# A change to a kernel

A Trainium2 kernel in raw Bass. Each change is traced through the code before it is run; then its result is given, and at the end why.

## The inputs

From the reference program:

~~~python
D_MODEL = 1024
BATCH = 1
SEQ = 256
DEPTH = 2
CONV_CH = D_MODEL // 2
CONV_WIDTH = 31
NSA_HEADS = 8
NSA_KV_HEADS = 2
HEAD_DIM = (D_MODEL // 2) // NSA_HEADS
CMP_BLOCK = 32
CMP_STRIDE = 16
CMP_HIDDEN = 256
SEL_BLOCK = 64
SEL_TOP_N = 16
WINDOW = 512
Q_BLOCK = 128
FORCE_SCORE = 1e4
SHORT_CONV_WIDTH = 3
MEM_LEN = 256
XA_HEADS = 4
XA_HEAD_DIM = D_MODEL // XA_HEADS
N_GROUPS = 4
EXPERTS_PER_GROUP = 8
N_EXPERTS = N_GROUPS * EXPERTS_PER_GROUP
EXPERT_HIDDEN = D_MODEL // 2
EXPERT_TOP_K = 2
DISPATCH_ROWS = 256
DN_ALPHA = (2 * DEPTH) ** 0.25
DN_BETA = (8 * DEPTH) ** -0.25
LN_EPS = 1e-5
NEG_INF = -1e30
KV_COLS = NSA_KV_HEADS * HEAD_DIM
EVEN_SPLIT_SIZES = (CONV_CH, CONV_CH, NSA_HEADS * HEAD_DIM, KV_COLS, KV_COLS, KV_COLS, KV_COLS, KV_COLS, KV_COLS, 3 * NSA_HEADS)
EVEN_IN_COLS = sum(EVEN_SPLIT_SIZES)
kernel_name = 'hybrid_conformer_nsa_shortconv_hmoe'
~~~

The reference program's inputs, by name, type and shape:

~~~text
x: float32 [1, 256, 1024]
mem: float32 [1, 256, 1024]
mem_wk: float32 [1024, 1024]
mem_wv: float32 [1024, 1024]
ev_w_in: float32 [1, 1024, 2328]
ev_conv_w: float32 [1, 31, 512]
ev_conv_b: float32 [1, 512]
ev_cnorm_g: float32 [1, 512]
ev_cnorm_b: float32 [1, 512]
ev_cmp_pe_k: float32 [1, 32, 64]
ev_cmp_w1_k: float32 [1, 2048, 256]
ev_cmp_w2_k: float32 [1, 256, 64]
ev_cmp_pe_v: float32 [1, 32, 64]
ev_cmp_w1_v: float32 [1, 2048, 256]
ev_cmp_w2_v: float32 [1, 256, 64]
ev_w_out: float32 [1, 1024, 1024]
od_w_in: float32 [1, 1024, 3072]
od_conv_w: float32 [1, 3, 1024]
od_w_out: float32 [1, 1024, 1024]
ln_mix_g: float32 [2, 1024]
ln_mix_b: float32 [2, 1024]
xa_wq: float32 [2, 1024, 1024]
xa_wo: float32 [2, 1024, 1024]
ln_xa_g: float32 [2, 1024]
ln_xa_b: float32 [2, 1024]
moe_wg: float32 [2, 1024, 4]
moe_bg: float32 [2, 4]
moe_we: float32 [2, 1024, 4, 8]
moe_be: float32 [2, 4, 8]
moe_w1: float32 [2, 32, 1024, 512]
moe_w3: float32 [2, 32, 1024, 512]
moe_w2: float32 [2, 32, 512, 1024]
ln_ffn_g: float32 [2, 1024]
ln_ffn_b: float32 [2, 1024]
~~~

## The kernel

This version passes the check below. Parts that the changes do not touch are left out, as marked.

~~~python
# ... lines 1 to 3 stand in the diff
F32 = mybir.dt.float32
BF16 = mybir.dt.bfloat16
U32 = mybir.dt.uint32
I32 = mybir.dt.int32
ACT = mybir.ActivationFunctionType
ALU = mybir.AluOpType
AX = mybir.AxisListType.X
P = 128
D = 1024
S = 256
TT = S // P
KC = D // P
DEPTH = 2
CONV_CH = D // 2
CC = CONV_CH // P
TAPS = 31
PAD = TAPS - 1
# ... lines 21 to 23 left out
NCMP = (S - 32) // CMP_STRIDE + 1
XH = 4
NG = 4
EPG = 8
NE = NG * EPG
CAP = 32
# ... lines 30 to 37 stand in the diff
GELU_A = 0.044715
GELU_B = 0.7978845608028654
LN_COUNT = 3 * DEPTH
C_CB, C_CG, C_CN, C_OD, C_PK, C_PV, C_ALL = 0, 4, 8, 12, 36, 52, 68
class Steps:
    def __init__(self, eng, sem):
        self.eng, self.sem, self.n = eng, sem, 0
    def mark(self, ins):
        ins.then_inc(self.sem, 1)
        self.n += 1
        return self.n
    def wait(self, n=None):
        self.eng.wait_ge(self.sem, self.n if n is None else n)
    def do(self, ins):
        self.mark(ins)
        self.wait()
def program(nc, T, out):
    ctx = ExitStack()
    with ctx:
        def sb(name, shape, dt=F32):
            return ctx.enter_context(nc.sbuf_tensor(name, shape, dt))
# ... lines 59 to 80 stand in the diff
        pcT = sb("pcT", [16, 2, S])
        k_cmpT = sb("k_cmpT", [P, 2, 16])
        v_cmp = sb("v_cmp", [16, 2, HD])
# ... lines 84 to 87 left out
        scr = sb("scr", [P, 2, S])
        ident = sb("ident", [P, P])
        tri = sb("tri", [P, P])
        ones = sb("ones", [P, P])
        onesc = sb("onesc", [P, P])
        causal = sb("causal", [P, P])
        causal16 = sb("causal16", [P, P], BF16)
        ident16 = sb("ident16", [P, P], BF16)
        cmask = sb("cmask", [P, TT, 16])
# ... lines 97 to 107 stand in the diff
        wr = sb("wr", [P, DEPTH, KC, NG + NE])
        rbias = sb("rbias", [P, DEPTH, NG + NE])
        lg = sb("lg", [P, TT, NG + NE])
# ... lines 111 to 116 left out
        etmp = sb("etmp", [P, TT, NG, EPG])
        e01 = sb("e01", [P, 2, TT, EPG])
        rs = sb("rs", [P, 8, TT])
# ... lines 120 to 128 stand in the diff
            for names, sizes in shapes:
                n = 1
                for x_ in sizes:
                    n *= x_
                v_ = flat[:, at:at + n]
                at += n
                if len(sizes) > 1:
# ... lines 136 to 159 stand in the diff
        x_loaded = sem("x_loaded")
        mem_loaded = sem("mem_loaded")
        rows_loaded = sem("rows_loaded")
# ... lines 163 to 193 left out
        xT_half = sem("xT_half")
        gexp_in = sem("gexp_in")
        gexp = sem("gexp")
# ... lines 197 to 205 stand in the diff
                self.hid_done = sem(f"{name}_hid_done")
                self.tanh_done = sem(f"{name}_tanh_done")
                self.glu_done = sem(f"{name}_glu_done")
                self.hidden_ready = sem(f"{name}_hidden_ready")
                self.hidT_ready = sem(f"{name}_hidT_ready")
                self.comb_done = sem(f"{name}_comb_done")
                self.comb_ready = sem(f"{name}_comb_ready")
                self.y_done = sem(f"{name}_y_done")
                self.y_ready = sem(f"{name}_y_ready")
                self.scattered = sem(f"{name}_scattered")
                self.disp_built = sem(f"{name}_disp_built")
# ... lines 217 to 230 stand in the diff
        def claim(pe, key, bank=None):
            b = rotation[0] if bank is None else bank
            if bank is None:
                rotation[0] = (b + 1) % 8
            if fills[b]:
                pe.wait_ge(bank_drained[b], fills[b])
# ... lines 237 to 239 left out
        def filled(ins, key):
            ins.then_inc(bank_filled[bank_of[key][0]], 1)
        def wait_filled(eng, key):
            b, n = bank_of[key]
            eng.wait_ge(bank_filled[b], n)
            return banks[b]
        def drained(ins, key):
            ins.then_inc(bank_drained[bank_of[key][0]], 1)
# ... lines 248 to 268 stand in the diff
                slot_last[s] = (weights_used, len(order))
                sp.dma_start(dst_view(ring[:, s, :]), src).then_inc(loaded[s], 16)
            def load_cols(key, w, c0, n=512):
# ... lines 272 to 276 left out
            sp.dma_start(x[:, :, :], T["x"][0].rearrange("(t p) d -> p t d", p=P)).then_inc(x_loaded, 16)
            load_cols("av", T["ev_w_in"][0], 0)
            load_cols("ag", T["ev_w_in"][0], 512)
            sp.dma_start(rows1[0:TAPS * CC, :], T["ev_conv_w"][0].rearrange("j (c p) -> (j c) p", p=P)).then_inc(rows_loaded, 16)
            for c, n in ((C_CB, "ev_conv_b"), (C_CG, "ev_cnorm_g"), (C_CN, "ev_cnorm_b")):
                sp.dma_start(rows2[c:c + CC, :], T[n][0].rearrange("(c p) -> c p", p=P)).then_inc(rows_loaded, 16)
            sp.dma_start(rows2[C_OD:C_OD + 24, :], T["od_conv_w"][0].rearrange("j (c p) -> (j c) p", p=P)).then_inc(rows_loaded, 16)
            for c, n in ((C_PK, "ev_cmp_pe_k"), (C_PV, "ev_cmp_pe_v")):
                sp.dma_start(rows2[c:c + 16, :], T[n][0].rearrange("(j l) d -> j (l d)", l=2)).then_inc(rows_loaded, 16)
            sp.dma_start(gb[:, :, :], T["mem"][0].rearrange("(t p) d -> p t d", p=P)).then_inc(mem_loaded, 16)
# ... lines 287 to 290 left out
            load_cols("mk1", T["mem_wk"], 512)
            for b, n in enumerate(("ev_cmp_w1_k", "ev_cmp_w1_v")):
                load(f"c{b}", lambda r: r.rearrange("p (j n) -> p j n", j=16),
# ... lines 294 to 303 stand in the diff
                    load_out("wo_mix0b", T["ev_w_out"][0], 512)
                else:
                    for h in range(2):
                        for part, c0 in (("c", D), ("h", 2 * D), ("b", 0)):
                            load_cols(f"od_{part}{h}", T["od_w_in"][0], c0 + 512 * h)
                    load_out("wo_mix1a", T["od_w_out"][0], 0)
                    load_out("wo_mix1b", T["od_w_out"][0], 512)
                for h in range(2):
# ... lines 312 to 342 stand in the diff
            sp.wait_ge(stored, 16 * TT)
        @block.tensor
        def _(pe):
            mm = nc.tensor.matmul
            used = [0]
            def release(ins, key):
                assert order[used[0]] == key, (order[used[0]], key)
                used[0] += 1
                ins.then_inc(weights_used, 1)
            def keep_warm(ps, n):
                for _ in range(n):
                    mm(ps[:, :], zero16[:, 0:P], zero16[:, :], start=True, stop=True)
            def transposed(key, src):
                for t in range(TT):
                    for h in range(2):
                        ps = claim(pe, (key, t, h))
                        if key[0] == "n" and h == 0:
                            if t == 1 or key[1] % 3 == 2:
                                keep_warm(ps, (20, 10)[t])
                            pe.wait_ge(n_ready, 2 * key[1] + t + 1)
# ... lines 363 to 580 left out
            for L in range(DEPTH):
# ... lines 582 to 646 left out
                    xattend(h)
                    if h > 0:
                        xweigh(h - 1)
# ... lines 650 to 655 stand in the diff
                for t in range(TT):
                    for h in range(2):
                        wait_drained(pe, (("n", 3 * L + 1), t, h))
# ... lines 659 to 666 left out
                ps = claim(pe, ("pos", L))
                keep_warm(ps, 15)
# ... lines 669 to 683 stand in the diff
                        for q in range(Q):
                            w = D // Q
# ... lines 686 to 692 stand in the diff
                                     start=(k == 0), stop=(k == KC - 1))
                    ins.then_inc((fam.w1_used, fam.hid_done)[m], 1)
                def turn(fam, dg):
                    for t in range(TT):
# ... lines 697 to 703 stand in the diff
                            ins = mm(bY[qs[q], 0:n], hidT[:, c, :], w[:, c, q * n:(q + 1) * n], start=(c == 0), stop=(c == 3))
                    ins.then_inc(fam.y_done, 1)
                def scatter(fam, cb, yy):
                    for t in range(TT):
                        for q in range(Q):
                            n = D // Q
# ... lines 710 to 768 stand in the diff
                if L + 1 < DEPTH:
                    transposed(("n", 3 * L + 2), x)
        def gain_bias(eng, ops, st, i, t):
            eng.wait_ge(gb_loaded, 32 * (i + 1))
            if i < LN_COUNT - 1:
                for h in range(2):
                    wait_filled(eng, (("n", i), t, h))
            else:
                eng.wait_ge(n_ready, 2 * i + t + 1)
            st.do(ops.tensor_tensor(x[:, t, :], x[:, t, :], gb[:, 0, :], ALU.mult))
            ops.tensor_tensor(x[:, t, :], x[:, t, :], gb[:, 1, :], ALU.add).then_inc(x_ready[t], 1)
        def norm_dve(st, v, i):
            if i == 0:
                v.wait_ge(small_loaded, 16 * 12)
            def stats(t):
                if i:
                    v.wait_ge(x_ready[t], i)
                for h in range(2):
# ... lines 787 to 797 left out
                    else:
                        key = ("f", i, t, h)
# ... lines 800 to 809 left out
            def to_xT(t):
# ... lines 811 to 813 left out
                pv = ps[:, :].rearrange("p (k s) -> p k s", k=4)
# ... lines 815 to 838 left out
        def _(v):
            st = Steps(v, dve_step)
            tt, ts, stt, cp = nc.vector.tensor_tensor, nc.vector.tensor_scalar, nc.vector.scalar_tensor_tensor, nc.vector.tensor_copy
# ... lines 842 to 872 left out
            base = st.n
# ... lines 874 to 928 left out
            for r in range(2):
                ps = wait_filled(v, ("sc", r))
                for t in range(TT):
                    sv = ps[:, t * 64:(t + 1) * 64].rearrange("p (c n) -> p c n", n=16)[:, :, 0:NCMP]
                    pv = pc[:, t, :, :].rearrange("p (c r) n -> p r c n", r=2)[:, r, :, 0:NCMP]
# ... lines 934 to 964 left out
            def soft_out(h, t):
# ... lines 966 to 971 left out
                pv = prob[:, h % 2, t, 0:2 * n].rearrange("p (b k) -> p b k", b=2)
# ... lines 973 to 985 left out
            for L in range(DEPTH):
# ... lines 987 to 1005 left out
                def x_out(h):
# ... lines 1007 to 1010 left out
                    pv = prob[:, h % 2, :, 0:S]
                    tt(pv, pv, s2.unsqueeze(2).to_broadcast([P, 2, S]), ALU.mult).then_inc(prob_ready, 1)
                x_in(0)
                for h in range(XH):
# ... lines 1015 to 1018 left out
                    drained(cp(probT[:, h % 2, 0, :, :], ps[:, :].rearrange("p (m s) -> p m s", m=2)), ("xp", L, h))
# ... lines 1020 to 1022 left out
                drained(tt(lg[:, :, :], ps[:, 0:128].rearrange("p (t n) -> p t n", t=TT)[:, :, 0:NG + NE],
# ... lines 1024 to 1031 left out
                st.mark(ts(rs[:, 0, :], top[:, :, 0, 0], -1.0, None, ALU.mult))
                st.wait()
                cp(topf[:, :, 0, :], topi[:, :, 0, :]).then_inc(gexp_in, 1)
# ... lines 1035 to 1040 stand in the diff
                st.wait()
                for t in range(TT):
                    st.mark(nc.vector.tensor_reduce(esel[:, t, :], etmp[:, t, :, :].rearrange("p g e -> p e g"), AX, ALU.add))
# ... lines 1044 to 1050 left out
                tt(rs[:, 2, :], top[:, :, 1, 1], top[:, :, 1, 0], ALU.subtract).then_inc(eexp_in, 1)
# ... lines 1052 to 1058 left out
                for t in range(TT):
                    ins = tt(mk[:, t, :, :], ohg[:, t, :].unsqueeze(2).to_broadcast([P, NG, EPG]),
                             esel[:, t, :].unsqueeze(1).to_broadcast([P, NG, EPG]), ALU.mult)
# ... lines 1062 to 1075 stand in the diff
                    stt(out=glu, in0=th, scalar=1.0, in1=banks[5][:, 0:P], op0=ALU.add, op1=ALU.mult).then_inc(fam.glu_done, 1)
                def glu_out(fam):
# ... lines 1078 to 1090 stand in the diff
                st.do(tt(rs[:, 4, :], rs[:, 4, :], rs[:, 1, :], ALU.mult))
                st.do(nc.vector.reciprocal(rs[:, 4, :], rs[:, 4, :]))
                st.do(tt(rs[:, 5, :], rs[:, 4, :], rs[:, 3, :], ALU.mult))
# ... lines 1094 to 1096 left out
                v.wait_ge(mask_ready, L + 1)
                st.do(tt(esel[:, :, :], e01[:, 0, :, :], e01[:, 1, :, :], ALU.add))
                for t in range(TT):
# ... lines 1100 to 1170 stand in the diff
            st = Steps(a, act_step)
            act, cp = nc.scalar.activation, nc.scalar.copy
            for t in range(TT):
                ps = wait_filled(a, (("x",), t, 0))
                drained(cp(xT[:, 0:4, t * P:(t + 1) * P], ps[:, :].rearrange("p (k s) -> p k s", k=4)), (("x",), t, 0))
            for c in range(CC):
# ... lines 1177 to 1179 left out
                act(scr[:, c % 2, :], ps[:, S:2 * S], ACT.Tanh, scale=0.5).then_inc(sig_ready, 1)
            for t in range(TT):
                ps = wait_filled(a, (("mem",), t, 0))
                drained(cp(memT[:, 0:4, t * P:(t + 1) * P], ps[:, :].rearrange("p (k s) -> p k s", k=4)), (("mem",), t, 0))
            a.wait_ge(consts_ready, 2)
            cp(causal16[:, :], causal[:, :])
            cp(ident16[:, :], ident[:, :]).then_inc(masks16_ready, 1)
            for j in range(2):
                ps = wait_filled(a, ("q", j))
                drained(nc.scalar.mul(qT[:, 2 * j:2 * j + 2, :], ps[:, :].rearrange("p (c s) -> p c s", c=2), HD ** -0.5), ("q", j))
            ps = wait_filled(a, ("z",))
            zp = ps[:, :].rearrange("p (b s) -> p b s", b=2)
            for g in range(2):
                gg = slice(g * HD, (g + 1) * HD)
                cp(z[0:HD, :, g, :], zp[gg, :, :]).then_inc(z_ready, 1)
# ... lines 1195 to 1257 left out
            for L in range(DEPTH):
# ... lines 1259 to 1278 left out
                def evac_xo(h):
                    ps = wait_filled(a, ("xo", L, h))
                    drained(cp(oT[:, 2 * h:2 * h + 2, :], ps[:, :].rearrange("p (c s) -> p c s", c=2)), ("xo", L, h))
# ... lines 1282 to 1297 left out
                def first_half(fam, n1):
                    a.wait_ge(fam.w1_used, n1)
                    act(th, banks[5][:, 0:P], ACT.Tanh, scale=0.5).then_inc(fam.tanh_done, 1)
                def second_half(fam, n1, cb, yy):
                    a.wait_ge(fam.comb_done, n1)
# ... lines 1303 to 1324 stand in the diff
        def _(g):
            st = Steps(g, pool_step)
            ms, sel = nc.gpsimd.memset, nc.gpsimd.affine_select
            st.do(ms(ident[:, :], 0.0))
            sel(out=ident[:, :], in_=ident[:, :], compare_op=ALU.not_equal, fill=1.0, base=0,
                pattern=[[-1, P]], channel_multiplier=1).then_inc(consts_ready, 1)
# ... lines 1331 to 1338 left out
            for m in range(2):
                for s, n in enumerate(("ln_mix", "ln_xa", "ln_ffn")):
                    dst = lngT[:, :, m, :].rearrange("p (l s) k -> p s l k", s=3)[:, s, :, :]
                    g.dma_start(dst, T[f"{n}_{'gb'[m]}"].rearrange("l (p k) -> p l k", k=KC)).then_inc(small_loaded, 16)
            g.dma_start(rbias[:, :, 0:NG], T["moe_bg"].unsqueeze(0).to_broadcast([P, DEPTH, NG])).then_inc(bias_loaded, 16)
            g.dma_start(rbias[:, :, NG:NG + NE], T["moe_be"].rearrange("l g e -> l (g e)").unsqueeze(0).to_broadcast([P, DEPTH, NE])).then_inc(bias_loaded, 16)
            ms(ones[:, :], 1.0)
# ... lines 1346 to 1354 stand in the diff
            st.do(ms(cbias[:, :, :], 0.0))
            sel(out=tri[:, :], in_=tri[:, :], compare_op=ALU.is_gt, fill=0.0, base=0, pattern=[[1, P]], channel_multiplier=-1)
            sel(out=causal[:, :], in_=causal[:, :], compare_op=ALU.is_ge, fill=NEG, base=0, pattern=[[-1, P]], channel_multiplier=1)
            pat = [[P, TT], [-CMP_STRIDE, 16]]
            sel(out=cmask[:, :, :], in_=cmask[:, :, :], compare_op=ALU.is_ge, fill=0.0, base=-31, pattern=pat, channel_multiplier=1)
            sel(out=cbias[:, :, :], in_=cbias[:, :, :], compare_op=ALU.is_ge, fill=NEG, base=-31, pattern=pat, channel_multiplier=1).then_inc(consts_ready, 1)
            def load_gb(i):
                n = ("ln_mix", "ln_xa", "ln_ffn")[i % 3]
                for m in range(2):
                    g.dma_start(gb[:, m, :], T[f"{n}_{'gb'[m]}"][i // 3:i // 3 + 1, :].to_broadcast([P, D])).then_inc(gb_loaded, 16)
# ... lines 1365 to 1396 left out
~~~

## The check

Each version is built for the chip and then run in the instruction-level simulator with its race detector on. The run must end, and the outputs must be finite and agree with the reference within bounds. A version can fail by a data race, a semaphore race, a deadlock, NaN or inf, wrong values, a read of memory that it has not written, or a refusal by the build. The simulator fills memory that was never written with NaN and refuses most reads of bytes that still belong to an earlier tile.

## Change 1, to the kernel above

~~~diff
--- before.py
+++ after.py
@@ -1,3 +1,4 @@
+import math
 from contextlib import ExitStack
 import concourse.bass as bass
 from concourse import mybir
@@ -30,8 +31,10 @@
 Q = 4
 ROUNDS = S // CAP
 RING = 6
-SETS = RING // 3
-TURNS = NE // SETS
+SLOTS = 9
+SETS = 3
+TURNS = (NE + SETS - 1) // SETS
+UNITS = NE + TT * S // CAP
 ALPHA = (2 * DEPTH) ** 0.25
 EPS = 1e-5
 NEG = -1e30
@@ -59,22 +62,27 @@
         def sem(name):
             return ctx.enter_context(nc.semaphore(name))
         ring = sb("ring", [P, RING, 4096])
+        extra = []
+        def views(name, *shapes):
+            sizes = [math.prod(d) for d in shapes]
+            region = sb(name, [P, max(4096, sum(sizes))])
+            extra.append(region)
+            found, at = [], 0
+            for dims, n in zip(shapes, sizes):
+                names = " ".join("abcd"[:len(dims)])
+                found.append(region[:, at:at + n].rearrange(f"p ({names}) -> p {names}", **dict(zip("abcd", dims))))
+                at += n
+            return found
+        qT, aT, kT, blocks = views("slot6", (CC, S), (CC, PAD + S), (2, 2 * S), (2, 16, 2, 16))
+        prob, probT = views("slot7", (2, 2, 2 * S), (2, 2, TT, S))
         x = sb("x", [P, TT, D])
         xT = sb("xT", [P, KC, S])
-        memT = sb("memT", [P, KC, S])
+        memT, oT = views("slot8", (KC, S), (KC, S))
         qxT = memT
-        oT = sb("oT", [P, KC, S])
         mem_kT = sb("mem_kT", [P, KC, S])
         mem_v = sb("mem_v", [P, TT, D])
         gb = sb("gb", [P, 2, D])
-        qT = sb("qT", [P, CC, S])
-        aT = sb("aT", [P, CC, PAD + S])
-        kT = sb("kT", [P, 2, 2 * S])
-        xgT = kT[:, :, :].rearrange("p a b -> p (a b)")[:, 0:KC * CAP].rearrange("p (k s) -> p k s", k=KC)
-        blocks = sb("blocks", [P, 2, 16, 2, 16])
         v_sb = sb("v_sb", [P, TT, 2, P])
-        prob = sb("prob", [P, 2, 2, 2 * S])
-        probT = sb("probT", [P, 2, 2, TT, S])
         z = prob[:, 0:1, :, :].rearrange("p o a (b s) -> p (o a) b s", b=2)
         ghid, gtmp = probT[0:64, 0, 0, 0, :], probT[0:64, 0, 0, 1, :]
         pc = sb("pc", [P, TT, HEADS, 16])
@@ -97,11 +105,11 @@
         cbias = sb("cbias", [P, TT, 16])
         zero16 = sb("zero16", [P, 512], BF16)
         half = sb("half", [P, TT])
-        iota = sb("iota", [P, CAP])
+        iota = sb("iota", [P, S + 1])
         eps = sb("eps", [P, 1])
-        round_caps = sb("round_caps", [P, ROUNDS - 1])
-        rows1 = sb("rows1", [P, P])
-        rows2 = sb("rows2", [C_ALL, P])
+        round_caps = sb("round_caps", [P, ROUNDS])
+        u = sb("u", [P, S])
+        rows1, rows2 = u[:, 0:P], u[0:C_ALL, P:2 * P]
         cw = sb("cw", [P, TAPS * CC])
         cols = sb("cols", [P, C_ALL])
         lngT = sb("lngT", [P, LN_COUNT, 2, KC])
@@ -120,9 +128,9 @@
         mask = sb("mask", [P, TT, NE])
         place = sb("place", [P, TT, NE])
         gate = sb("gate", [P, TT, NE])
-        counts = sb("counts", [P, 4, NE])
-        rounds = sb("rounds", [P, NE, 2], I32)
-        shifted = sb("shifted", [P, TT, 1])
+        beyond = sb("beyond", [NE, ROUNDS])
+        units_of = sb("units_of", [NE, 1])
+        units = sb("units", [1, DEPTH, 2, NE + 1], I32)
         def carve(t, shapes):
             flat = t[:].rearrange({3: "p a b -> p (a b)", 4: "p a b c -> p (a b c)", 5: "p a b c d -> p (a b c d)"}[len(t.shape)])
             at, found = 0, []
@@ -136,24 +144,20 @@
                     v_ = v_.rearrange(f"p ({names}) -> p {names}", **dict(zip(names.split(), sizes)))
                 found.append(v_)
             return found
-        hid, hidT, th, glu = carve(probT, [("n", (P,)), ("c s", (4, CAP)), ("n", (P,)), ("n", (P,))])
-        y, comb, disp, dispg = carve(prob, [
+        xgT, hid, hidT, th, glu, y, comb, disp, dispg = carve(xT, [
+            ("k s", (KC, CAP)),
+            ("n", (P,)), ("c s", (4, CAP)), ("n", (P,)), ("n", (P,)),
             ("n", (D // Q,)),
             ("n", (S,)),
             ("t s", (TT, CAP)),
             ("t q s", (TT, Q, CAP))])
-        more_disp, more_dispg = carve(blocks, [("t s", (TT, CAP)), ("t q s", (TT, Q, CAP))])
-        (more_xgT,) = carve(qT, [("k s", (KC, CAP))])
-        (more_y,) = carve(aT, [("n", (D // Q,))])
-        more_comb = scr[:, 0, :]
-        u = sb("u", [P, S])
         bn = sb("bn", [P, TT, 2, 6])
         mv = sb("mv", [P, TT, 2])
         rstd = sb("rstd", [P, TT, 1])
         esum = sb("esum", [P, TT, NG])
         vare = sb("vare", [P, TT, 1])
         banks = [ctx.enter_context(nc.psum_tensor(f"bank{i}", [P, 512], F32)) for i in range(8)]
-        loaded = [sem(f"loaded{i}") for i in range(RING)]
+        loaded = [sem(f"loaded{i}") for i in range(SLOTS)]
         weights_used = sem("weights_used")
         bank_filled = [sem(f"bank_filled{i}") for i in range(8)]
         bank_drained = [sem(f"bank_drained{i}") for i in range(8)]
@@ -197,9 +201,11 @@
         eexp_in = sem("eexp_in")
         eexp = sem("eexp")
         mask_ready = sem("mask_ready")
-        rounds_ready = sem("rounds_ready")
-        held_over = sem("held_over")
-        shift_done = [sem(f"shift_done{L}") for L in range(DEPTH)]
+        xa_done = sem("xa_done")
+        counted = sem("counted")
+        units_of_ready = sem("units_of_ready")
+        first_ready = sem("first_ready")
+        units_ready = sem("units_ready")
         class Family:
             def __init__(self, name):
                 self.w1_used = sem(f"{name}_w1_used")
@@ -217,14 +223,15 @@
                 self.disp_gated = sem(f"{name}_disp_gated")
                 self.gather_done = sem(f"{name}_gather_done")
                 self.gathered = sem(f"{name}_gathered")
-        main = Family("first")
-        over = [Family(f"more{L}") for L in range(DEPTH)]
-        slot_of, slot_uses, slot_last = {}, [0] * RING, [None] * RING
+        families = [Family(f"moe{L}") for L in range(DEPTH)]
+        slot_of, slot_uses, slot_last = {}, [0] * SLOTS, [None] * SLOTS
         order = []
         bank_of, fills, rotation = {}, [0] * 8, [0]
-        moe_base = []
+        moe_base, moe_slots = [], []
+        def slot_ap(s):
+            return ring[:, s, :] if s < RING else extra[s - RING][:, 0:4096]
         def slot(key):
-            return ring[:, slot_of[key][0], :]
+            return slot_ap(slot_of[key][0])
         def wait_loaded(eng, key):
             s, n = slot_of[key]
             eng.wait_ge(loaded[s], 16 * n)
@@ -248,21 +255,28 @@
         def wait_drained(eng, key):
             b, n = bank_of[key]
             eng.wait_ge(bank_drained[b], n)
-        def load_rounds(eng, e):
-            at_ = rounds[0:1, bass.ds(e, 1), :] if not isinstance(e, int) else rounds[0:1, e:e + 1, :]
-            n = eng.value_load(at_[:, 0, 0:1], min_val=0, max_val=ROUNDS - 1)
-            before = eng.value_load(at_[:, 0, 1:2], min_val=0, max_val=TT * S // CAP)
-            return n, before
+        def load_units(eng, L, e):
+            at_ = bass.ds(e, 1) if not isinstance(e, int) else slice(e, e + 1)
+            m = eng.value_load(units[0:1, L, 0, at_], min_val=0, max_val=ROUNDS)
+            first = eng.value_load(units[0:1, L, 1, at_], min_val=0, max_val=UNITS - 1)
+            return m, first
         block = ctx.enter_context(nc.Block())
         @block.sync
         def _(sp):
             at = [0]
+            def wait_free(s):
+                last = slot_last[s]
+                if last is None:
+                    return
+                if len(last) == 2:
+                    sp.wait_ge(last[0], last[1])
+                else:
+                    m, first = load_units(sp, last[1], last[2])
+                    sp.wait_ge(last[0], first + m)
             def load(key, dst_view, src):
                 s = at[0] % RING
                 at[0] += 1
-                last = slot_last[s]
-                if last is not None:
-                    sp.wait_ge(last[0], last[1])
+                wait_free(s)
                 slot_uses[s] += 1
                 slot_of[key] = (s, slot_uses[s])
                 order.append(key)
@@ -294,10 +308,10 @@
                      T[n][0].rearrange("(j p) n -> p j n", p=P))
             load_cols("mv0", T["mem_wv"], 0)
             load_cols("mv1", T["mem_wv"], 512)
-            PARTS = (("moe_w1", "w1_used"), ("moe_w3", "hid_done"), ("moe_w2", "y_done"))
-            def expert_weights(name, L, i, j):
-                w = T[name][L].rearrange("(i j) a b -> i j a b", j=SETS)[i, j]
-                return w.rearrange("(p k) n -> p (k n)", p=P)
+            PARTS = ("moe_w1", "moe_w3", "moe_w2")
+            def expert_weights(name, L, e):
+                at_ = bass.ds(e, 1) if not isinstance(e, int) else slice(e, e + 1)
+                return T[name][L][at_].rearrange("o (p k) n -> p (o k n)", p=P)
             for L in range(DEPTH):
                 if L == 0:
                     load_out("wo_mix0a", T["ev_w_out"][0], 0)
@@ -312,31 +326,38 @@
                     load_cols(f"xq{L}{h}", T["xa_wq"][L], 512 * h)
                 for h in range(2):
                     load_out(f"xo{L}{'ab'[h]}", T["xa_wo"][L], 512 * h)
-                for s in range(RING):
-                    if slot_last[s] is not None:
-                        sp.wait_ge(slot_last[s][0], slot_last[s][1])
-                    sp.dma_start(ring[:, s, :], expert_weights(PARTS[s % 3][0], L, 0, s // 3)).then_inc(loaded[s], 16)
+                free = [(at[0] + k) % RING for k in range(RING)]
+                slots = ((free[0], free[1], 6), (free[2], free[3], 7), (free[4], free[5], 8))
+                moe_slots.append(slots)
                 moe_base.append(list(slot_uses))
-                sp.wait_ge(rounds_ready, L + 1)
-                e0 = L * NE
-                with sp.Fori(1, TURNS) as i:
+                slot_last[6] = (weights_used, order.index(f"wo_mix{L}b") + 1)
+                slot_last[7] = (xa_done, L + 1)
+                slot_last[8] = (weights_used, order.index(f"xo{L}b") + 1)
+                for j in range(SETS):
+                    for m_ in range(3):
+                        s = slots[j][m_]
+                        wait_free(s)
+                        sp.dma_start(slot_ap(s), expert_weights(PARTS[m_], L, j)).then_inc(loaded[s], 16)
+                fam = families[L]
+                used_up = (fam.w1_used, fam.hid_done, fam.y_done)
+                def next_expert(e, j):
+                    m, first = load_units(sp, L, e)
+                    for m_ in range(3):
+                        s = slots[j][m_]
+                        sp.wait_ge(used_up[m_], first + m)
+                        sp.dma_start(slot_ap(s), expert_weights(PARTS[m_], L, e + SETS)).then_inc(loaded[s], 16)
+                sp.wait_ge(units_ready, L + 1)
+                with sp.Fori(0, TURNS - 2) as i:
                     for j in range(SETS):
-                        n, before = load_rounds(sp, i * SETS + (j - SETS))
-                        for m in range(3):
-                            with sp.If(n > 0):
-                                sp.wait_ge((over[L].w1_used, over[L].hid_done, over[L].y_done)[m], before + n)
-                                sp.sem_inc(held_over, 1)
-                            sp.wait_ge((main.w1_used, main.hid_done, main.y_done)[m], i * SETS + (e0 + j - SETS + 1))
-                            sp.dma_start(ring[:, 3 * j + m, :], expert_weights(PARTS[m][0], L, i, j)).then_inc(loaded[3 * j + m], 16)
-                for j in range(SETS):
-                    n, before = load_rounds(sp, NE - SETS + j)
-                    with sp.If(n > 0):
-                        sp.wait_ge(over[L].scattered, before + n)
-                        sp.sem_inc(held_over, 1)
-                for s in range(RING):
-                    slot_uses[s] += TURNS
-                    slot_last[s] = ((main.w1_used, main.hid_done, main.y_done)[s % 3], e0 + NE - SETS + s // 3 + 1)
-                at[0] = 0
+                        next_expert(i * SETS + j, j)
+                for e in range((TURNS - 2) * SETS, NE - SETS):
+                    next_expert(e, e % SETS)
+                for e in range(NE - SETS, NE):
+                    for m_ in range(3):
+                        s = slots[e % SETS][m_]
+                        slot_uses[s] += e // SETS + 1
+                        slot_last[s] = (used_up[m_], L, e)
+                at[0] = slots[(NE - SETS) % SETS][0]
             for t in reversed(range(TT)):
                 sp.wait_ge(x_ready[t], LN_COUNT)
                 sp.dma_start(out[0, t * P:(t + 1) * P, :], x[:, t, :]).then_inc(stored, 16)
@@ -650,6 +671,7 @@
                 xweigh(XH - 1)
                 for h in range(XH):
                     wait_drained(pe, ("xo", L, h))
+                pe.nop().then_inc(xa_done, 1)
                 out_projection(f"xo{L}", 3 * L + 1)
                 transposed(("n", 3 * L + 1), x)
                 ps = claim(pe, ("lg", L))
@@ -669,15 +691,17 @@
                 pe.wait_ge(mask_ready, L + 1)
                 mm(ps[:, 0:NE], tri[:, :], mask[:, 0, :], start=True, stop=True)
                 mm(ps[:, NE:2 * NE], tri[:, :], mask[:, 1, :], start=True, stop=False)
-                mm(ps[:, NE:2 * NE], ones[:, :], mask[:, 0, :], start=False, stop=True)
-                mm(ps[:, 64:64 + NE], ones[:, :], mask[:, 0, :], start=True, stop=False)
-                filled(mm(ps[:, 64:64 + NE], ones[:, :], mask[:, 1, :], start=False, stop=True), ("pos", L))
+                filled(mm(ps[:, NE:2 * NE], ones[:, :], mask[:, 0, :], start=False, stop=True), ("pos", L))
+                bX, b1, b3, bY = banks[4:8]
                 pe.wait_ge(bank_drained[7], fills[7])
-                keep_warm(banks[7], 6)
-                for b in range(4, 7):
+                for t in range(TT):
+                    ins = mm(bY[0:NE, 0:ROUNDS], mask[:, t, :], ones[:, 0:ROUNDS], start=(t == 0), stop=(t == TT - 1))
+                ins.then_inc(counted, 1)
+                for b in (5, 6):
                     pe.wait_ge(bank_drained[b], fills[b])
+                keep_warm(banks[6], 4)
+                pe.wait_ge(bank_drained[4], fills[4])
                 rotation[0] = 4
-                bX, b1, b3, bY = banks[4:8]
                 qs = [slice(q * CAP, (q + 1) * CAP) for q in range(Q)]
                 def gather(fam, d):
                     for t in range(TT):
@@ -686,7 +710,7 @@
                             ins = mm(bX[qs[q], 0:w], d[:, t, :], x[:, t, q * w:(q + 1) * w], start=(t == 0), stop=(t == TT - 1))
                     ins.then_inc(fam.gather_done, 1)
                 def hidden(fam, m, slot_, xg):
-                    w = ring[:, slot_, :].rearrange("p (k n) -> p k n", k=KC)
+                    w = slot_ap(slot_).rearrange("p (k n) -> p k n", k=KC)
                     for k in range(KC):
                         for q in range(Q):
                             ins = mm((b1, b3)[m][qs[q], 0:P], xg[:, k, :], w[:, k, q * P:(q + 1) * P],
@@ -697,7 +721,7 @@
                         ins = nc.tensor.transpose(bY[:, S + t * P:S + (t + 1) * P], dg[:, t, :, :].rearrange("p q s -> p (q s)"), ident[:, :])
                     ins.then_inc(fam.comb_done, 1)
                 def results(fam, slot_):
-                    w = ring[:, slot_, :].rearrange("p (c n) -> p c n", c=4)
+                    w = slot_ap(slot_).rearrange("p (c n) -> p c n", c=4)
                     n = D // Q
                     for c in range(4):
                         for q in range(Q):
@@ -710,59 +734,43 @@
                             ins = mm(acc[q][:, t * n:(t + 1) * n], cb[qs[q], t * P:(t + 1) * P], yy[qs[q], :],
                                      start=False, stop=False, skip_group_check=True)
                     ins.then_inc(fam.scattered, 1)
-                e0 = L * NE
+                fam = families[L]
                 for t in range(TT):
                     pe.wait_ge(x_ready[t], 3 * L + 2)
-                pe.wait_ge(main.disp_built, e0 + 1)
-                gather(main, disp)
-                def expert(i, j, last):
-                    e = i * SETS + j
-                    n1 = i * SETS + (e0 + j + 1)
-                    ready = [(i + (moe_base[L][3 * j + m] + 1)) * 16 for m in range(3)]
-                    pe.wait_ge(main.gathered, n1)
-                    pe.wait_ge(loaded[3 * j], ready[0])
-                    hidden(main, 0, 3 * j, xgT)
-                    pe.wait_ge(loaded[3 * j + 1], ready[1])
-                    hidden(main, 1, 3 * j + 1, xgT)
-                    pe.wait_ge(main.disp_gated, n1)
-                    turn(main, dispg)
-                    if not last:
-                        pe.wait_ge(main.disp_built, n1 + 1)
-                        gather(main, disp)
-                    pe.wait_ge(loaded[3 * j + 2], ready[2])
-                    pe.wait_ge(main.comb_ready, n1)
-                    pe.wait_ge(main.hidT_ready, n1)
-                    results(main, 3 * j + 2)
-                    pe.wait_ge(main.y_ready, n1)
-                    scatter(main, comb, y)
-                    pe.wait_ge(rounds_ready, L + 1)
-                    n, before = load_rounds(pe, e)
-                    with pe.If(n > 0):
-                        with pe.Fori(0, ROUNDS - 1) as r:
-                            with pe.If(n > r):
-                                fam = over[L]
-                                k1 = before + r + 1
-                                if not last:
-                                    pe.wait_ge(main.gathered, n1 + 1)
-                                pe.wait_ge(fam.disp_built, k1)
-                                gather(fam, more_disp)
-                                pe.wait_ge(fam.gathered, k1)
-                                hidden(fam, 0, 3 * j, more_xgT)
-                                hidden(fam, 1, 3 * j + 1, more_xgT)
-                                pe.wait_ge(fam.disp_gated, k1)
-                                turn(fam, more_dispg)
-                                pe.wait_ge(fam.comb_ready, k1)
-                                pe.wait_ge(fam.hidT_ready, k1)
-                                results(fam, 3 * j + 2)
-                                pe.wait_ge(fam.y_ready, k1)
-                                scatter(fam, more_comb, more_y)
+                pe.wait_ge(fam.disp_built, 1)
+                gather(fam, disp)
+                pe.wait_ge(units_of_ready, L + 1)
+                mm(bY[0:1, 64:64 + NE], units_of[:, :], ident[0:NE, 0:NE], start=True, stop=True)
+                mm(bY[0:1, 64 + NE:64 + 2 * NE], units_of[:, :], tri[0:NE, 0:NE], start=True, stop=True).then_inc(first_ready, 1)
+                pe.wait_ge(units_ready, L + 1)
+                def unit(s, ready, n):
+                    pe.wait_ge(fam.gathered, n)
+                    pe.wait_ge(loaded[s[0]], ready[0])
+                    hidden(fam, 0, s[0], xgT)
+                    pe.wait_ge(loaded[s[1]], ready[1])
+                    hidden(fam, 1, s[1], xgT)
+                    pe.wait_ge(fam.disp_gated, n)
+                    turn(fam, dispg)
+                    pe.wait_ge(fam.disp_built, n + 1)
+                    gather(fam, disp)
+                    pe.wait_ge(loaded[s[2]], ready[2])
+                    pe.wait_ge(fam.comb_ready, n)
+                    pe.wait_ge(fam.hidT_ready, n)
+                    results(fam, s[2])
+                    pe.wait_ge(fam.y_ready, n)
+                    scatter(fam, comb, y)
+                with nc.Fori(0, TURNS, engines=[pe.engine], head_slot={pe.engine: 0}) as i:
+                    for j in range(SETS):
+                        m, first = load_units(pe, L, i * SETS + j)
+                        s_ = moe_slots[L][j]
+                        ready = [(i + (moe_base[L][s_[k]] + 1)) * 16 for k in range(3)]
+                        with pe.Fori(0, ROUNDS // 2) as ra:
+                            with pe.If(m > ra * 2):
+                                with pe.Fori(0, 2) as rb:
+                                    with pe.If(m > ra * 2 + rb):
+                                        unit(s_, ready, first + ra * 2 + rb + 1)
+                                    pe.nop()
                             pe.nop()
-                        pe.nop()
-                with pe.Fori(0, TURNS - 1) as i:
-                    for j in range(SETS):
-                        expert(i, j, False)
-                for j in range(SETS):
-                    expert(TURNS - 1, j, j == SETS - 1)
                 for q in range(Q):
                     filled(mm(acc[q][:, :], zero16[:, 0:P], zero16[:, :], start=False, stop=True, skip_group_check=True),
                            ("f", 3 * L + 2, q))
@@ -1035,6 +1043,7 @@
                 v.wait_ge(gexp_in, L + 1)
                 st.do(tt(ohg[:, :, :], iota[:, 0:NG].unsqueeze(1).to_broadcast([P, TT, NG]),
                          topf[:, :, 0, 0:1].to_broadcast([P, TT, NG]), ALU.is_equal))
+                fam = families[L]
                 ev = lg[:, :, NG:NG + NE].rearrange("p t (g e) -> p t g e", g=NG)
                 for t in range(TT):
                     st.mark(tt(etmp[:, t, :, :], ev[:, t, :, :], ohg[:, t, :].unsqueeze(2).to_broadcast([P, NG, EPG]), ALU.mult))
@@ -1062,14 +1071,15 @@
                     if t == 0:
                         st.mark(ins)
                 ins.then_inc(mask_ready, 1)
-                def place_of(t_, e):
+                def column(t_, e):
                     return t_[:, :, bass.ds(e, 1)] if not isinstance(e, int) else t_[:, :, e:e + 1]
-                def build(fam, d, places):
-                    return tt(d, iota[:, :].unsqueeze(1).to_broadcast([P, TT, CAP]),
-                              places.to_broadcast([P, TT, CAP]), ALU.is_equal).then_inc(fam.disp_built, 1)
-                def weight(fam, d, dg, e):
-                    tt(dg, d.unsqueeze(2).to_broadcast([P, TT, Q, CAP]),
-                       place_of(gate, e).unsqueeze(3).to_broadcast([P, TT, Q, CAP]), ALU.mult).then_inc(fam.disp_gated, 1)
+                def build(e, r):
+                    at_ = slice(1, 1 + CAP) if isinstance(r, int) else bass.ds(r * CAP + 1, CAP)
+                    tt(disp, iota[:, at_].unsqueeze(1).to_broadcast([P, TT, CAP]),
+                       column(place, e).to_broadcast([P, TT, CAP]), ALU.is_equal).then_inc(fam.disp_built, 1)
+                def weight(e):
+                    tt(dispg, disp.unsqueeze(2).to_broadcast([P, TT, Q, CAP]),
+                       column(gate, e).unsqueeze(3).to_broadcast([P, TT, Q, CAP]), ALU.mult).then_inc(fam.disp_gated, 1)
                 def take(fam, xg):
                     nc.vector.transpose(xg, banks[4][:, 0:S].rearrange("p (q k) -> p k q", k=KC)).then_inc(fam.gathered, 1)
                 def silu_in(fam):
@@ -1078,13 +1088,26 @@
                     stt(out=hid, in0=glu, scalar=0.5, in1=banks[6][:, 0:P], op0=ALU.mult, op1=ALU.mult).then_inc(fam.hidden_ready, 1)
                 def turn(fam):
                     nc.vector.transpose(hidT, hid.rearrange("p (q c) -> p c q", c=4)).then_inc(fam.hidT_ready, 1)
+                def elements(n):
+                    v.wait_ge(fam.tanh_done, n)
+                    silu_in(fam)
+                    v.wait_ge(fam.glu_done, n)
+                    v.wait_ge(fam.hid_done, n)
+                    glu_out(fam)
+                    v.wait_ge(fam.hidden_ready, n)
+                    turn(fam)
                 ps = wait_filled(v, ("pos", L))
                 pv = ps[:, 0:2 * NE].rearrange("p (t e) -> p t e", t=TT)
-                st.do(stt(out=place[:, :, 0:NE], in0=pv, scalar=1.0, in1=mask[:, :, :], op0=ALU.add, op1=ALU.mult))
-                st.do(ts(place[:, :, 0:NE], place[:, :, 0:NE], -1.0, None, ALU.add))
-                e0 = L * NE
-                build(main, disp, place_of(place, 0))
-                drained(cp(counts[:, 0, :], ps[:, 64:64 + NE]), ("pos", L))
+                drained(stt(out=place[:, :, :], in0=pv, scalar=1.0, in1=mask[:, :, :], op0=ALU.add, op1=ALU.mult), ("pos", L))
+                wait_drained(v, ("pos", L))
+                build(0, 0)
+                v.wait_ge(counted, L + 1)
+                st.do(tt(beyond[:, :], banks[7][0:NE, 0:ROUNDS], round_caps[0:NE, :], ALU.is_gt))
+                nc.vector.tensor_reduce(units_of[:, :], beyond[:, :], AX, ALU.add).then_inc(units_of_ready, 1)
+                v.wait_ge(fam.gather_done, 1)
+                take(fam, xgT)
+                v.wait_ge(first_ready, L + 1)
+                cp(units[0:1, L, :, 0:NE], banks[7][0:1, 64:64 + 2 * NE].rearrange("p (f e) -> p f e", f=2)).then_inc(units_ready, 1)
                 v.wait_ge(gexp, L + 1)
                 v.wait_ge(eexp, L + 1)
                 st.do(ts(rs[:, 4, :], rs[:, 3, :], 1.0, None, ALU.add))
@@ -1100,71 +1123,30 @@
                     st.mark(tt(gate[:, t, 0:NE].rearrange("p (g e) -> p g e", g=NG), ohg[:, t, :].unsqueeze(2).to_broadcast([P, NG, EPG]),
                                esel[:, t, :].unsqueeze(1).to_broadcast([P, NG, EPG]), ALU.mult))
                 st.wait()
-                v.wait_ge(main.disp_built, e0 + 1)
-                weight(main, disp, dispg, 0)
-                v.wait_ge(main.gather_done, e0 + 1)
-                take(main, xgT)
-                v.wait_ge(main.disp_gated, e0 + 1)
-                build(main, disp, place_of(place, 1))
-                wait_drained(v, ("pos", L))
-                st.do(ts(counts[:, 1, :], counts[:, 0, :], float(CAP), None, ALU.is_gt))
-                for r_ in range(2, ROUNDS):
-                    st.do(stt(out=counts[:, 1, :], in0=counts[:, 0, :], scalar=float(r_ * CAP), in1=counts[:, 1, :], op0=ALU.is_gt, op1=ALU.add))
-                st.do(nc.vector.tensor_copy(rounds[:, :, 0], counts[:, 1, :]))
-                a_, b_ = 1, 2
-                for step in (1, 2, 4, 8, 16):
-                    st.mark(cp(counts[:, b_, 0:step], counts[:, a_, 0:step]))
-                    st.do(tt(counts[:, b_, step:NE], counts[:, a_, step:NE], counts[:, a_, 0:NE - step], ALU.add))
-                    a_, b_ = b_, (3 if a_ == 1 else a_)
-                st.mark(nc.vector.memset(rounds[:, 0, 1:2], 0))
-                cp(rounds[:, 1:NE, 1], counts[:, a_, 0:NE - 1]).then_inc(rounds_ready, 1)
-                v.wait_ge(rounds_ready, L + 1)
-                def expert(i, j, left):
-                    e = i * SETS + j
-                    n1 = i * SETS + (e0 + j + 1)
-                    v.wait_ge(main.tanh_done, n1)
-                    silu_in(main)
-                    v.wait_ge(main.glu_done, n1)
-                    v.wait_ge(main.hid_done, n1)
-                    glu_out(main)
-                    v.wait_ge(main.hidden_ready, n1)
-                    turn(main)
-                    if left > 0:
-                        v.wait_ge(main.gather_done, n1 + 1)
-                        take(main, xgT)
-                        v.wait_ge(main.comb_done, n1)
-                        v.wait_ge(main.disp_built, n1 + 1)
-                        weight(main, disp, dispg, e + 1)
-                    if left > 1:
-                        v.wait_ge(main.disp_gated, n1 + 1)
-                        build(main, disp, place_of(place, e + 2))
-                    n, before = load_rounds(v, e)
-                    with v.If(n > 0):
-                        with v.Fori(0, ROUNDS - 1) as r:
-                            with v.If(n > r):
-                                fam = over[L]
-                                k1 = before + r + 1
-                                ts(shifted[:, :, :], place_of(place, e), round_caps[:, bass.ds(r, 1)], None, ALU.subtract).then_inc(shift_done[L], 1)
-                                v.wait_ge(shift_done[L], k1)
-                                build(fam, more_disp, shifted[:, :, :])
-                                v.wait_ge(fam.gather_done, k1)
-                                take(fam, more_xgT)
-                                v.wait_ge(fam.disp_built, k1)
-                                weight(fam, more_disp, more_dispg, e)
-                                v.wait_ge(fam.tanh_done, k1)
-                                silu_in(fam)
-                                v.wait_ge(fam.glu_done, k1)
-                                v.wait_ge(fam.hid_done, k1)
-                                glu_out(fam)
-                                v.wait_ge(fam.hidden_ready, k1)
-                                turn(fam)
-                            v.nop()
+                v.wait_ge(units_ready, L + 1)
+                with v.Fori(0, NE) as e:
+                    m, first = load_units(v, L, e)
+                    with v.Fori(0, ROUNDS // 2) as ra:
+                        with v.If(m > ra * 2):
+                            with v.Fori(0, 2) as rb:
+                                with v.If(m > ra * 2 + rb):
+                                    r = ra * 2 + rb
+                                    n = first + r
+                                    with v.If(n > 0):
+                                        v.wait_ge(fam.disp_gated, n)
+                                        build(e, r)
+                                        elements(n)
+                                        v.wait_ge(fam.comb_done, n)
+                                        v.wait_ge(fam.gather_done, n + 1)
+                                        take(fam, xgT)
+                                    v.nop()
+                                    v.wait_ge(fam.disp_built, n + 1)
+                                    weight(e)
+                                v.nop()
                         v.nop()
-                with v.Fori(0, TURNS - 1) as i:
-                    for j in range(SETS):
-                        expert(i, j, 2)
-                for j in range(SETS):
-                    expert(TURNS - 1, j, SETS - 1 - j)
+                v.sem_inc(fam.disp_built, 1)
+                m, first = load_units(v, L, NE - 1)
+                elements(first + m)
                 norm_dve(st, v, 3 * L + 2)
         @block.scalar
         def _(a):
@@ -1303,22 +1285,19 @@
                     cp(cb, banks[7][:, S:2 * S]).then_inc(fam.comb_ready, 1)
                     a.wait_ge(fam.y_done, n1)
                     cp(yy, banks[7][:, 0:D // Q]).then_inc(fam.y_ready, 1)
-                e0 = L * NE
-                with a.Fori(0, TURNS) as i:
-                    for j in range(SETS):
-                        n1 = i * SETS + (e0 + j + 1)
-                        first_half(main, n1)
-                        second_half(main, n1, comb, y)
-                        a.wait_ge(rounds_ready, L + 1)
-                        n, before = load_rounds(a, i * SETS + j)
-                        with a.If(n > 0):
-                            with a.Fori(0, ROUNDS - 1) as r:
-                                with a.If(n > r):
-                                    k1 = before + r + 1
-                                    first_half(over[L], k1)
-                                    second_half(over[L], k1, more_comb, more_y)
+                fam = families[L]
+                a.wait_ge(units_ready, L + 1)
+                with a.Fori(0, NE) as e:
+                    m, first = load_units(a, L, e)
+                    with a.Fori(0, ROUNDS // 2) as ra:
+                        with a.If(m > ra * 2):
+                            with a.Fori(0, 2) as rb:
+                                with a.If(m > ra * 2 + rb):
+                                    n = first + ra * 2 + rb + 1
+                                    first_half(fam, n)
+                                    second_half(fam, n, comb, y)
                                 a.nop()
-                            a.nop()
+                        a.nop()
                 if L + 1 < DEPTH:
                     norm_act(a, 3 * L + 2)
         @block.gpsimd
@@ -1346,9 +1325,10 @@
             ms(onesc[:, :], 1.0 / CONV_CH)
             ms(half[:, :], -0.5)
             ms(eps[:, :], EPS)
-            nc.gpsimd.iota(iota[:, :], pattern=[[1, CAP]], base=0, channel_multiplier=0, allow_small_or_imprecise_dtypes=True)
-            for r_ in range(1, ROUNDS):
-                ms(round_caps[:, r_ - 1:r_], float(r_ * CAP))
+            nc.gpsimd.iota(iota[:, :], pattern=[[1, S + 1]], base=0, channel_multiplier=0, allow_small_or_imprecise_dtypes=True)
+            for r_ in range(ROUNDS):
+                ms(round_caps[:, r_:r_ + 1], float(r_ * CAP) if r_ else -1.0)
+            ms(units[:, :, :, NE:NE + 1], 0)
             ms(tri[:, :], 1.0)
             ms(causal[:, :], 0.0)
             ms(cmask[:, :, :], 1.0)
~~~

### Trace

1. Hunks in order.
- Constants: RING 6 plus 3 extra slots, SETS 3, TURNS 11, UNITS 48.
- Buffers: qT/aT/kT/blocks in slot6, prob/probT in slot7, memT/oT in slot8; iota widened to 257, round_caps to 8; rows1/rows2 placed in u; counts, rounds and shifted replaced by beyond, units_of and units; MoE scratch carved from xT.
- Semaphores: one Family per layer; xa_done, counted, units_of_ready, first_ready, units_ready.
- SP: wait_free, new weight stream.
- PE: counts and prefix in bank 7, `unit` loop.
- DVE, ACT: one loop over experts and rounds.
- Pool: iota, caps, a zero in units column NE.

2. Space and views. slot6 holds 1024+1144+1024+1024 = 4216 words, slot7 2048+2048, slot8 2048+2048: 12408 in all, the same as the eight removed tensors. Growth elsewhere is 225+1+8+1+132 = 367 words against 256+128+64+2 = 450 removed. The xT carve takes 256+4·128+256+256+64+256 = 1600 of 2048 words. Everything fits.

3. Counting. `mm(bY[0:NE, 0:ROUNDS], mask[:, t, :], ones[:, 0:ROUNDS]...)` gives each expert's count on its own partition, in 8 columns. round_caps is -1, 32, ..., 224, so `is_gt` summed gives m = max(1, ceil(count/32)). An expert with 0 rows has m = 1, with 33 rows m = 2, with 256 rows m = 8. With 512 assignments the sum is at most 32+16 = 48, so first is at most 47, which is the `max_val`. One PSUM and one SBUF input is legal on VectorE.

4. Prefix. `ident[0:NE, 0:NE]` as moving operand copies units_of to columns 64..95. tri is 1 where i - p > 0, so the second product is the exclusive prefix, in 96..127. Does the second start flag spoil the first? The Trainium skill says such a matmul clears bits, not data, over the bank and quadrant; nothing accumulates there before DVE's copy reads it, so the data survives. The copy lands as [f, e] = [m, first], matching `units[0:1, L, 0/1, at_]`.

5. Bank 7 collisions. PE writes counts, DVE reads after `counted`; PE writes the prefix only after `units_of_ready`, which follows `st.do` of that read. DVE reads again after `first_ready`, and PE does not run `turn` until `units_ready`. keep_warm went to bank 6, after its drain wait. No overlap is left.

6. Place and build. place = (pos+1)·mask, so an unselected token holds 0. Round r compares with iota[r·32+1 .. r·32+32]; r = 7 reaches index 256, inside 257, and value 0 never matches. `build(0, 0)` follows `wait_drained(v, ("pos", L))`, whose increment sits on the stt itself, so its read of place is ordered.

7. Are disp and xT safe to reuse? The router product reads xT before mask_ready, and "pos" is filled only after mask_ready, so PE has finished with xT when disp is written. At layer end the next xT fill needs PE transposes issued after the scatter matmuls; matmuls complete in program order by the Trainium skill's TensorE page.

8. First unit. DVE: disp_built 1; PE gathers, gather_done 1; DVE takes, gathered 1. PE then waits units_of_ready, which DVE issued before its gather_done wait, so there is no cycle. In the loop n = 0 skips the body, waits disp_built 1 and weights: disp_gated 1. PE unit n = 1 needs gathered 1 and disp_gated 1, then turns, then waits disp_built 2.

9. Middle unit. DVE at n = 1 waits disp_gated 1, builds (disp_built 2), runs elements(1), waits comb_done 1 and gather_done 2, takes (gathered 2), waits disp_built 2, weights. disp is overwritten after gather 1 and weight 1; xgT after hid_done 1; dispg after comb_done 1. PE overwrites bank 4 after gathered 1 and banks 5 and 6 after hidT_ready 1. ACT writes comb for n+1 after comb_done n+1, later on PE than scatter n. Each reuse has its wait.

10. Last unit N. Builds number N, so PE's `disp_built, n + 1` would stall; `v.sem_inc(fam.disp_built, 1)` supplies N+1. Can it overtake a build? The last iteration waited disp_built N before `weight(e)`, so no build is outstanding. The surplus gather reads old finite disp into bank 4, which nothing takes. `elements(first + m)` for expert 31 is elements(N).

11. PE trips: 11·3 = 33, so e = 32 is read. Column NE is zeroed by Pool, in both halves and both layers, giving m = 0 and no unit. That memset precedes the consts_ready increment from Pool's last select; where PE takes up that order stands in omitted lines. DVE, by contrast, loops to 32 exactly, as does ACT.

12. Weight stream. The first nine loads serve e = 0..2. Fori(0, 9) covers e = 0..26 and loads 3..29; the static tail e = 27, 28 loads 30, 31. Sets 0 and 1 use 11 loads, set 2 uses 10; `slot_uses += e // SETS + 1` gives 10, 11, 11 for e = 29, 30, 31. PE waits (i+base+1)·16, which agrees. SP waits first+m on w1_used, hid_done, y_done: all units of expert e done. Every expert has m ≥ 1, so no load goes unwaited.

13. Loading over live activations. slot6 waits wo_mix's release, slot8 that of xo b, whose matmuls read oT. For slot7, `pe.nop().then_inc(xa_done, 1)` is suspect: the PSUM page warns that a nop fires on dispatch. Here it follows waits for every ("xo", L, h) drain; ACT drained only after those matmuls completed, and these are the last probT readers, so the nop need not wait for anything more. In layer 1 the overwritten slot_last of 6..8 is harmless, since wo_mix1b and the rest come after layer 0's experts on PE.

14. Layer 1 ring restart: `at[0] = slots[2][0]`, the set of e = 29, first to finish. wait_free's triple reads units of layer 0 after units_ready 1, and the layer 1 copy writes other bytes.

15. rows1/rows2 in u: they are needed for cw and cols, and the first writer of u stands in omitted lines. Whether odd-layer code relies on zeros in aT's padding is omitted as well. Neither shows a fault in print. `nc.Fori(... engines=[pe.engine], head_slot=...)` is a builder form the Trainium skill does not describe.

16. Weighing: no counted wait is short, no bank is shared unordered, and shapes agree. The riskiest new access is the DMA of weights into slot7 over prob and probT; the xo drain waits ahead of the nop close it. The residual risk is u's and aT's unseen users and the builder's loop form. The forecast is that the version passes.

Verdict before the run: it passes the check (chance of passing: 73 in 100).

### Result

The version passed the check. It also gave the right result on a Trainium2 chip.

## Why change 1 passed

A near version deadlocked:

~~~text
DeadlockException: Deadlock detected!
simulate(): machine quiescent with 43 timeline(s) still parked — deadlock:
  core 0 I-2064: parked on SemWait { wait: SyncWait { sync_type: semaphore, id: 183, ant_name: Some("moe0_disp_built"), wait_mode: sem_ge_reg, wait_value: None, wait_reg: Some("PE_tmp_2061") }, receive_overhead_ns: 29 }
  core 0 I-432: parked on SemWait { wait: SyncWait { sync_type: semaphore, id: 109, ant_name: Some("weights_used"), wait_mode: sem_ge_imm, wait_value: Some(18), wait_reg: None }, receive_overhead_ns: 0 }
[cut]
~~~

From that version to this one:

~~~diff
--- before.py
+++ after.py
@@ -1145,4 +1145,5 @@
                                 v.nop()
                         v.nop()
+                v.sem_inc(fam.disp_built, 1)
                 m, first = load_units(v, L, NE - 1)
                 elements(first + m)
~~~

The end of the unit stream could most easily have broken. On PE every `unit` runs `pe.wait_ge(fam.disp_built, n + 1)` before gathering for the next unit, the last unit included.

With N units in a layer, `build(0, 0)` gives one increment. The DVE loop builds again only inside `with v.If(n > 0)`, for n = 1 to N-1. That makes N builds, while PE's last wait asks for N+1. `v.sem_inc(fam.disp_built, 1)` supplies the missing one. It cannot stand in for a late build, because the loop's last trip waits for `disp_built` to reach N before `weight(e)`. The surplus gather reads finite old `disp`, and no `take` uses its result.

The near version lacks only that line. Its message names `moe0_disp_built` under a register-held wait, `PE_tmp_2061`, which fits PE's wait at `n + 1`. The register's value is not printed, so the last unit of layer 0 is the likely place. The park on `weights_used` at 18 is likely SP, held behind PE; the remaining timelines are cut.

The deciding rule, that a counted wait needs as many increments as it asks for, comes from the code and is borne out by the message. The passing version also gave the right result on a chip; the near version on a chip is not run.

The trace in hindsight. Step 10 decided it: it counted N builds against PE's wait for N+1, named `v.sem_inc(fam.disp_built, 1)` as the supplier, and showed it cannot overtake a build. The near version's deadlock without that line bears this out. 

Step 16 named the slot7 weight DMA as the riskiest access instead; the pass shows no fault there either. Steps 11 and 15 left open PE's order after Pool's memset of the `units` column, the earlier users of `u`, the padding of `aT`, and the `nc.Fori` form. These rested on left-out lines or on the builder; the check met no fault in them, and the chip run gave the right result.

To carry over. When a pipelined loop drops its special last trip and always prefetches the next unit, count the producer's increments against the consumer's final wait, and check that any extra increment comes after every real one.
